# A change to a kernel

A Trainium2 kernel in raw Bass for eight cores. Each change is traced through the code before it is run; then its result is given, and at the end why.

## The inputs

From the reference program:

~~~python
D_MODEL = 1024
BATCH = 32
SEQ = 256
DEPTH = 4
DEC_BATCH = 2
DEC_SEQ = 1024
GRID_W = 64
N_MIXERS = 2
EXPAND = 2
D_INNER = EXPAND * D_MODEL
CONV_K = 31
RET_HEADS = 4
RET_DK = D_MODEL // RET_HEADS
RET_DV = D_INNER // RET_HEADS
CHUNK = 128
ROPE_BASE = 10000.0
EPS = 1e-6
N_CONV = (DEPTH + 1) // 2
N_RET = DEPTH // 2
def setup_inputs(seed: int = 0) -> dict:
    key = jax.random.key(seed)
    ks = jax.random.split(key, 24)
    f32 = jnp.float32
    nrm = lambda k, shape, s: jax.random.normal(k, shape, f32) * s
    base_decay = np.log(-np.log(1.0 - 2.0 ** (-5.0 - np.arange(RET_HEADS)))).astype(np.float32)
    return {
        "x_prompt": nrm(ks[0], (BATCH, SEQ, D_MODEL), 1.0),
        "x_sample": nrm(ks[1], (DEC_BATCH, DEC_SEQ, D_MODEL), 1.0),
        "c": nrm(ks[2], (DEC_BATCH, D_MODEL), 1.0),
        "state_ret": nrm(ks[3], (DEC_BATCH, N_RET, 2, RET_HEADS, RET_DK, RET_DV), 0.5),
        "c_ctx": nrm(ks[4], (D_MODEL,), 1.0),
        "ada_w": nrm(ks[5], (DEPTH, D_MODEL, 3 * D_MODEL), D_MODEL ** -0.5),
        "ada_b": nrm(ks[6], (DEPTH, 3 * D_MODEL), 0.01),
        "norm_g": 1.0 + nrm(ks[7], (DEPTH, D_MODEL), 0.01),
        "final_norm_g": 1.0 + nrm(ks[8], (D_MODEL,), 0.01),
        "conv_w_in": nrm(ks[9], (N_CONV, D_MODEL, 3 * D_INNER), D_MODEL ** -0.5),
        "conv_dw": nrm(ks[10], (N_CONV, CONV_K, D_INNER), CONV_K ** -0.5),
        "conv_dw_b": nrm(ks[11], (N_CONV, D_INNER), 0.01),
        "conv_ln_g": 1.0 + nrm(ks[12], (N_CONV, D_INNER), 0.01),
        "conv_ln_b": nrm(ks[13], (N_CONV, D_INNER), 0.01),
        "conv_w_out": nrm(ks[14], (N_CONV, D_INNER, D_MODEL), D_INNER ** -0.5),
        "ret_w_in": nrm(ks[15], (N_RET, D_MODEL, 2 * D_MODEL + 2 * D_INNER), D_MODEL ** -0.5),
        "ret_log_decay": jnp.asarray(base_decay)[None, None, :] + nrm(ks[16], (N_RET, 2, RET_HEADS), 0.1),
        "ret_gn_g": 1.0 + nrm(ks[17], (N_RET, D_INNER), 0.01),
        "ret_w_out": nrm(ks[18], (N_RET, D_INNER, D_MODEL), D_INNER ** -0.5),
    }
~~~

## The kernel

This version passes the check below. Parts that the changes do not touch are left out, as marked.

~~~python
import numpy as np
from contextlib import ExitStack
import concourse.bass as bass
import concourse.mybir as mybir
from concourse.bass_utils import run_bass_kernel_spmd
F32 = mybir.dt.float32
BF16 = mybir.dt.bfloat16
AF = mybir.ActivationFunctionType
ALU = mybir.AluOpType
D = 1024
DI = 2048
T = 1280
SEG = 256
NSEG = 5
KW = 31
NPH = 4
# ... lines 17 to 19 left out
SEGM = 64
H = 4
NL = 4
EPS = 1e-6
BLKS = [(0, 512), (512, 512), (1024, 256)]
BI = range(3)
UPW = NSEG * SEGW
YW = NSEG * SEGM
# ... lines 28 to 35 left out
    def mark(self, key):
        self.n += self.step
        self.table[key] = self.n
        return self.sem, self.step
    def at(self, key):
        return self.table.get(key, 0) if self.draft else self.table[key]
class Stream:
# ... lines 43 to 45 left out
    def wait_ge(self, count, key):
        v = count.at(key)
        if v > self.passed.get(count.name, 0):
            self.passed[count.name] = v
            self.e.wait_ge(count.sem, v)
class Banks:
    def __init__(self):
        self.where = {}
# ... lines 54 to 59 left out
        return self.put(key, min(ring, key=lambda b: (self.age.get(b, 0), b)))
# ... lines 61 to 63 left out
        before = self.holder.get(bank)
        self.holder[bank] = key
        self.where[key] = bank
        return bank, before
class Draft:
    def wait_ge(self, sem, v):
        return self
    def then_inc(self, sem, v):
        return self
    def matmul(self, *a, **k):
        return self
# ... lines 75 to 144 left out
def build_program():
# ... lines 146 to 150 left out
    prm_d = din("prm", [128, NPRM])
# ... lines 152 to 154 left out
    cdw_d = din("cdw", [2, 128, 64 * NTAP * NPH])
# ... lines 156 to 163 left out
    with ExitStack() as es:
        def sb(name, shape, dt):
            return es.enter_context(nc.sbuf_tensor(name, shape, dt))
        XT = sb("XT", [128, 8, T], F32)
        HT = sb("HT", [128, 8, T], BF16)
        PRM = sb("PRM", [128, NPRM], F32)
        CONDT = sb("CONDT", [128, 16], F32)
        SCT = sb("SCT", [128, 8, 2], BF16)
# ... lines 172 to 178 stand in the diff
        WB = [sb(f"WB{i}", [128, 4096], BF16) for i in range(2)]
        ADA = [sb(f"ADA{i}", [128, 8, 128], BF16) for i in range(2)]
        RSB = sb("RSB", [128, 512], F32)
        TF = [sb(f"TF{i}", [128, 512], F32) for i in range(4)]
        TB = [sb(f"TB{i}", [128, 512], BF16) for i in range(4)]
        FST = [sb(f"FST{i}", [128, 2, 512], F32) for i in range(2)]
        SMALL = sb("SMALL", [128, 64], F32)
        LG = sb("LG", [128, 24], F32)
        EPSC = sb("EPSC", [128, 1], F32)
        COLS = sb("COLS", [128, 4, 8], F32)
        ARF = sb("ARF", [128, 3584], F32)
        AR = sb("AR", [128, 38016], BF16)
        ps = [es.enter_context(nc.psum_tensor(f"ps{i}", [128, 512], F32)) for i in range(8)]
        psb = [ps[i][:].bitcast(BF16) for i in range(8)]
        PSTAT = 5
        PSTATS = (5, 4, 5)
        CONV = (0, 1, 2, 3, 4, 6, 7)
        TAIL = (0, 1, 2, 3, 6, 7)
        STEPS = [(ft, bi) for bi in BI for ft in range(8)]
        ALL = tuple(range(8))
# ... lines 199 to 208 left out
        UPF = [WB[i][:, 0:2880].rearrange("p (c f w) -> p c f w", c=2, f=NPH) for i in range(2)]
# ... lines 210 to 213 left out
        TAPS = ARF[:, 0:64 * NTAP * NPH]
# ... lines 215 to 217 left out
        V = [AR[:, i * 5120:(i + 1) * 5120].rearrange("p (t v) -> p t v", t=10) for i in range(2)]
        R1 = AR[:, 10240:15360].rearrange("p (r t) -> p r t", r=4)
        KS = AR[:, 15360:20480].rearrange("p (t w k) -> p t w k", t=10, w=2)
        ST = [AR[:, 20480 + i * 4096:24576 + i * 4096].rearrange("p (r d v) -> p r d v", r=4, d=2) for i in range(2)]
        QS = AR[:, 28672:32768].rearrange("p (r w d t) -> p r w d t", r=4, w=2, d=2)
        SG = AR[:, 32768:37888].rearrange("p (t v) -> p t v", t=10)
        PT = [x.rearrange("p (j i) -> p j i", j=2) for x in (TB[0][:], TB[1][:], TB[2][:], TB[3][:], RSB[:].bitcast(BF16)[:, 0:512])]
        COS = ARF[:, 0:1024]
        SIN = ARF[:, 1024:2048]
        DT = ARF[:, 2048:2560]
        WQ = ARF[:].bitcast(BF16)[:, 5120:5632].rearrange("p (w i) -> p w i", w=2)
        E1 = ARF[:, 2816:2944]
        E2 = ARF[:, 2944:3072]
        DIJ = ARF[:, 3072:3200]
        FS = [FST[0], FST[1]]
# ... lines 233 to 238 stand in the diff
            o, ww = POFF[name]
            return PRM[:, o + a:o + a + (ww - a if w is None else w)]
        isS = prm("isS")
        def x_done(l, kt, bi):
            return ("free", ("o", l, kt, bi) if l % 2 == 0 else ("o", l, H - 1, kt, bi))
        def rsb(l, bi):
            t0, n = BLKS[bi]
# ... lines 246 to 250 left out
        def conv_out(ct, bi):
            a, w = 128 * bi, BLKS[bi][1] // 4
            return C[:, ct, :, a:a + w]
        def by_phase(tile, bi):
            return tile[:, :BLKS[bi][1]].rearrange("p (f t) -> p f t", f=NPH)
        def chunks_of(rows):
            return rows.rearrange("p t (f m) -> p f t m", f=NPH)
        pe_done = Count(nc, "pe_done")
        act_done = Count(nc, "act_done")
        dve_done = Count(nc, "dve_done")
        pool_done = Count(nc, "pool_done")
# ... lines 262 to 275 left out
        c_in = [Count(nc, f"c_in{k}", 16) for k in range(2)]
# ... lines 277 to 279 left out
        y_out = [Count(nc, f"y_out{k}", 16) for k in range(4)]
        counts = [pe_done, act_done, dve_done, pool_done, prm_in, cond_in, *wo_in, wo3_in, *wx_in, *wg_in, *cwo_in, rope_in, taps_in, *u4_in, *c_in,
                  *x_in, *ada0_in, *wa_in, *wb_in, *ada_in, *ext_in, *st_out[0], *st_out[1], *y_out]
        banks = Banks()
        def ada_slot(l, ot):
            return ot % 4
# ... lines 286 to 295 stand in the diff
            return wx_in[ct - 2] if l == 0 and ct in (2, 3) else wa_in[ct % 2]
        def mods_after(pr, k):
            return 0 if pr == 0 and k < 3 else 2 if k == 3 and 1 <= pr <= 5 else 1
        GATES = [(ct, bi) for ct in range(12) for bi in BI] + [(ct, bi) for bi in BI for ct in range(12, 16)]
        def gate_weights(ct):
            return WA[ct // 2 % 2][:, ct % 2]
        def todo_of(l):
            return [(l, ot) for ot in range(16, 24) if l % 2 == 0] + [(l + 1, ot) for ot in range(24 if l % 2 == 0 else 16) if l < 3]
        def tensor_program(e):
            q = Stream(e)
            todo = []
            def claim(key, at=None, ring=None):
                bank, before = banks.take_of(key, ring) if at is None else banks.put(key, at)
                for c in (act_done, dve_done):
                    if ("free", before) in c.table:
                        q.wait_ge(c, ("free", before))
                return ps[bank]
            def mod_group(l, ot):
                pm = claim(("mod", l, ot), ring=ALL if l == 2 and ot < 16 else CONV if l or ot >= 16 else TAIL)
# ... lines 315 to 325 left out
            def mod_drain(k):
                for _ in range(min(k, len(todo))):
                    mod_group(*todo.pop(0))
            def rms_sum(l, kt, bi):
                n = BLKS[bi][1]
                pst = claim(("ms", l, bi), at=PSTATS[bi]) if kt == 0 else ps[PSTATS[bi]]
                q.wait_ge(pool_done, "ones")
                q.wait_ge(act_done, ("sq", l, bi, kt))
                e.matmul(pst[:, :n], lhsT=ONESD[:], rhs=TB[kt % 4][:, :n], start=(kt == 0), stop=(kt == 7)).then_inc(*pe_done.mark(("sqmm", l, bi, kt)))
# ... lines 335 to 358 left out
            def tail(l, out, last_zt=None):
                for i, (ft, bi) in enumerate(STEPS):
                    out(ft, bi)
                    if i >= 3:
                        rms_sum(l + 1, *STEPS[i - 3])
                    if i == 4 and last_zt is not None:
                        last_zt()
                for kt, bi in STEPS[-3:]:
                    rms_sum(l + 1, kt, bi)
            def conv_layer(l):
# ... lines 369 to 372 left out
                for pr in range(8):
                    if pr + 1 < 8:
                        for k in range(2):
                            for bi in BI:
                                conv_ab(l, 2 * pr + 2 + k, bi)
                            mod_drain(mods_after(pr, k))
# ... lines 379 to 403 stand in the diff
                q.wait_ge(cwo_in[ft], l)
                q.wait_ge(dve_done, ("z", l, 12, bi))
                for c in range(15):
                    if c > 12:
                        q.wait_ge(dve_done, ("z", l, c, bi))
                    e.matmul(by_phase(po, bi), lhsT=wv[:, c, :], rhs=conv_out(c, bi), start=(c == 0), stop=False)
                q.wait_ge(dve_done, ("z", l, 15, bi))
                e.matmul(by_phase(po, bi), lhsT=wv[:, 15, :], rhs=conv_out(15, bi), start=False, stop=True).then_inc(*pe_done.mark(("o", l, ft, bi)))
            def ret_qk(l, h, which, bi):
                t0, n = BLKS[bi]
                for x in range(2):
                    pq = claim(("qk", l, h, which, bi, x), ring=ALL if h else CONV)
# ... lines 416 to 421 left out
            def ret_vg(l, h, which, t):
                pv = claim(("vg", l, h, which, t), ring=ALL if (h, which) != (0, 0) else CONV)
# ... lines 424 to 428 left out
                e.matmul(pv[:], lhsT=HT[:, 7, t * 128:(t + 1) * 128], rhs=wv[:, 7, :], start=False, stop=True).then_inc(*pe_done.mark(("vg", l, h, which, t)))
# ... lines 430 to 453 left out
            def ret_kv(l, h, d, r):
                for dkt in range(2):
                    pp = claim(("kv", l, h, d, r, dkt), ring=ALL)
                    q.wait_ge(act_done, ("ks", l, h, r))
                    q.wait_ge(act_done, ("free", ("vg", l, h, 0, 2 * r + 1)))
                    e.matmul(pp[:], lhsT=KS[:, 2 * r, d, dkt * 128:(dkt + 1) * 128], rhs=V[h % 2][:, 2 * r, :], start=True, stop=False)
                    e.matmul(pp[:], lhsT=KS[:, 2 * r + 1, d, dkt * 128:(dkt + 1) * 128], rhs=V[h % 2][:, 2 * r + 1, :], start=False, stop=True).then_inc(*pe_done.mark(("kv", l, h, d, r, dkt)))
            def ret_o(l, h, r):
                for c in range(2):
# ... lines 463 to 466 left out
                    last = e.matmul(po[:], lhsT=PT[r][:, 1, c * 128:(c + 1) * 128], rhs=V[h % 2][:, 2 * r, :], start=False, stop=(r == 4))
                    if r < 4:
                        q.wait_ge(dve_done, ("qs", l, h, r))
                        for d in range(2):
                            q.wait_ge(act_done, ("st", l, h, d, r))
                            for dkt in range(2):
                                last = e.matmul(po[:], lhsT=QS[:, r, d, dkt, c * 128:(c + 1) * 128], rhs=ST[d][:, r, dkt, :], start=False, stop=(d == 1 and dkt == 1))
                    last.then_inc(*pe_done.mark(("ro", l, h, t)))
# ... lines 475 to 483 left out
            def ret_out(l, h, ft, bi):
# ... lines 485 to 488 left out
                if h < 3:
                    q.wait_ge(wo_in[ft // 2 % 2], (l, h, ft // 2))
# ... lines 491 to 496 left out
                e.matmul(pov, lhsT=w[:, 3], rhs=chunks_of(V[h % 2][:, ta:tb, 384:512]), start=False, stop=True).then_inc(*pe_done.mark(("o", l, h, ft, bi)))
            def ret_layer(l):
# ... lines 499 to 503 left out
                for h in range(H):
                    ret_kt(l, h, 0)
                    ret_kt(l, h, 3)
                    for s in range(NSEG):
# ... lines 508 to 520 left out
                        if h == H - 1:
                            mod_drain(2)
                    for r in range(NSEG):
# ... lines 524 to 535 left out
                        if h == H - 1:
                            mod_drain(1)
                mod_drain(1)
# ... lines 539 to 551 left out
        def scalar_program(e):
            q = Stream(e)
            def rms_square(l, kt, bi):
# ... lines 555 to 567 left out
                e.activation(out=TB[kt % 4][:, :n], in_=XT[:, kt, t0:t0 + n], func=AF.Square).then_inc(*act_done.mark(("sq", l, bi, kt)))
            def rms_rs(l, bi):
                n = BLKS[bi][1]
                q.wait_ge(pe_done, ("sqmm", l, bi, 7))
                q.wait_ge(pool_done, "ones")
# ... lines 573 to 575 left out
                e.activation(out=rs, in_=ps[PSTATS[bi]][:, :n], func=AF.Ln, bias=EPSC[:], scale=1.0).then_inc(*act_done.mark(("free", ("ms", l, bi))))
                q.wait_ge(act_done, ("free", ("ms", l, bi)))
                e.activation(out=rs, in_=rs, func=AF.Exp, scale=-0.5).then_inc(*act_done.mark(("rs", l, bi)))
            def rms_ht(l, kt, bi):
# ... lines 580 to 582 left out
                if l % 2 == 0:
                    to, of = HT[:, kt, t0:t0 + n], TF[kt % 4][:, :n]
                else:
                    to = chunks_of(HT[:, kt, t0:t0 + n].rearrange("p (t i) -> p t i", i=128))
                    of = TF[kt % 4][:, :n].rearrange("p (f t m) -> p f t m", t=n // 128, m=32)
                e.activation(out=to, in_=of, func=AF.Identity, bias=sh, scale=1.0).then_inc(*act_done.mark(("ht", l, bi, kt)))
# ... lines 589 to 592 left out
            def conv_sigmoid(l, ct, bi):
                n = BLKS[bi][1]
                i = AB.index((ct, bi))
# ... lines 596 to 599 left out
                if i >= 2:
                    q.wait_ge(dve_done, ("free", ("a", l) + AB[i - 2]))
                e.activation(out=SIG[i % 2][:, :n], in_=ps[banks.where[("b", l, ct, bi)]][:, :n], func=AF.Sigmoid).then_inc(*act_done.mark(("free", ("b", l, ct, bi))))
            def conv_evict(l, j, ct):
                c, sl = ct % 2, ct // 2 % 2
                for g in range(4):
                    q.wait_ge(pe_done, ("y", l, ct, g))
# ... lines 607 to 620 stand in the diff
                    if i == 1 and last_z is not None:
                        last_z()
                    if i == 11:
                        rms_rs(l + 1, 0)
                    if i >= 12 and l + 1 < NL:
                        rms_ht(l + 1, *STEPS[i - 12])
                    if i == 19:
                        rms_rs(l + 1, 1)
                if l + 1 < NL:
                    for kt in range(4, 8):
                        rms_ht(l + 1, kt, 1)
                rms_rs(l + 1, 2)
                if l + 1 < NL:
                    for kt in range(8):
                        rms_ht(l + 1, kt, 2)
            def conv_layer(l, j):
# ... lines 637 to 644 left out
                        for kt in range(8):
                            rms_ht(l, kt, 2)
                for pr in range(8):
                    if pr + 1 < 8:
                        for ct in (2 * pr + 2, 2 * pr + 3):
                            for bi in BI:
# ... lines 651 to 658 stand in the diff
                    e.activation(out=m2[:, :n], in_=m2[:, :n], func=AF.Ln).then_inc(*act_done.mark(("cln", l, bi)))
                    q.wait_ge(act_done, ("cln", l, bi))
                    e.activation(out=RS[:, BLKS[bi][0]:BLKS[bi][0] + n], in_=m2[:, :n], func=AF.Exp, scale=-0.5).then_inc(*act_done.mark(("crs", l, bi)))
                for i, (ct, bi) in enumerate(GATES):
                    t0, n = BLKS[bi]
                    q.wait_ge(pe_done, ("g", l, ct, bi))
                    if i >= 2:
                        q.wait_ge(dve_done, ("z", l) + GATES[i - 2])
                    e.activation(out=TB[2 * (i % 2)][:, :n], in_=ps[banks.where[("g", l, ct, bi)]][:, :n], func=AF.Silu).then_inc(*act_done.mark(("free", ("g", l, ct, bi))))
                    q.wait_ge(dve_done, ("t1", l, ct, bi))
                    e.activation(out=TB[2 * (i % 2) + 1][:, :n], in_=TF[i % 4][:, :n], func=AF.Silu, scale=prm("lng", j * 16 + ct, 1), bias=prm("lnb", j * 16 + ct, 1)).then_inc(*act_done.mark(("yb", l, ct, bi)))
                ret_columns(l + 1, j)
                ret_decays(l + 1, 0)
                tail(l)
            def ret_columns(l, j):
                q.wait_ge(prm_in, "prm")
                e.activation(out=LG[:, 0:8], in_=prm("ld", j * 8, 8), func=AF.Exp).then_inc(*act_done.mark(("lg0", l)))
                q.wait_ge(dve_done, ("lg", l))
                for h in range(H):
                    lgf, lgb = LG[:, h:h + 1], LG[:, 4 + h:5 + h]
                    e.activation(out=COLS[:, h, 0:1], in_=prm("c127mp"), func=AF.Exp, scale=lgf)
                    e.activation(out=COLS[:, h, 1:2], in_=prm("c255mp"), func=AF.Exp, scale=lgf)
                    e.activation(out=COLS[:, h, 2:3], in_=prm("cp"), func=AF.Exp, scale=lgb)
                    e.activation(out=COLS[:, h, 3:4], in_=prm("c128pp"), func=AF.Exp, scale=lgb)
                    e.activation(out=COLS[:, h, 4:5], in_=lgf, func=AF.Exp, scale=256.0)
                    e.activation(out=COLS[:, h, 5:6], in_=lgb, func=AF.Exp, scale=256.0).then_inc(*act_done.mark(("cols", l, h)))
            def ret_decays(l, h):
# ... lines 686 to 692 left out
                e.activation(out=E2, in_=prm("dneg"), func=AF.Exp, scale=lgb).then_inc(*act_done.mark(("e2", l, h)))
# ... lines 694 to 698 left out
                e.activation(out=WQ[:, 1, 128:256], in_=prm("row128mi"), func=AF.Exp, scale=lgb).then_inc(*act_done.mark(("decays", l, h)))
            def ret_r1(l, h, which):
                t0, n = BLKS[2]
                for x in range(2):
                    q.wait_ge(pe_done, ("qk", l, h, which, 2, x))
                    e.activation(out=R1[:, which * 2 + x, t0:t0 + n], in_=ps[banks.where[("qk", l, h, which, 2, x)]][:, :n], func=AF.Copy,
                                 scale=0.0625 if which else 1.0).then_inc(*act_done.mark(("free", ("qk", l, h, which, 2, x))))
                act_done.table[("r1", l, h, which, 2)] = act_done.n
            def ret_v(l, h, t):
# ... lines 708 to 710 left out
                e.activation(out=V[h % 2][:, t, :], in_=ps[banks.where[("vg", l, h, 0, t)]][:], func=AF.Copy).then_inc(*act_done.mark(("free", ("vg", l, h, 0, t))))
            def ret_gate(l, h, t):
# ... lines 713 to 715 left out
                e.activation(out=SG[:, t, :], in_=ps[banks.where[("vg", l, h, 1, t)]][:], func=AF.Silu).then_inc(*act_done.mark(("free", ("vg", l, h, 1, t))))
            def ret_ks(l, h, r):
# ... lines 718 to 725 left out
                e.activation(out=KS[:, 2 * r + 1, 1, :], in_=pb[:, 256:512], func=AF.Identity, scale=COLS[:, h, 3:4]).then_inc(*act_done.mark(("free", ("kt", l, h, r))))
                act_done.table[("ks", l, h, r)] = act_done.n
            def ret_state(l, h, d, r):
# ... lines 729 to 734 left out
                e.activation(out=ST[d][:, r], in_=FS[d][:], func=AF.Identity, scale=isS).then_inc(*act_done.mark(("st", l, h, d, r)))
            def ret_last_state(l, h):
                for d in range(2):
                    q.wait_ge(dve_done, ("s", l, h, d, 0 if d else 3))
                    for dkt in range(2):
# ... lines 740 to 742 left out
                        e.activation(out=FS[d][:, dkt, :], in_=ps[banks.where[k]][:], func=AF.Copy).then_inc(*act_done.mark(("free", k)))
                    act_done.table[("s", l, h, d, 4)] = act_done.n
            def ret_sqrt(l, h, r):
# ... lines 746 to 748 left out
                e.activation(out=SMALL[:, b0 + 16:b0 + 18], in_=mv[:, :, 1], func=AF.Sqrt, bias=EPSC[:], scale=1.0).then_inc(*act_done.mark(("sd", l, h, r)))
            def ret_scale(l, h, r):
                b0 = ((h * NSEG + r) % 2) * 32
                for c in range(2):
                    q.wait_ge(dve_done, ("rsd", l, h, r))
                    e.activation(out=SG[:, 2 * r + c, :], in_=TF[2 + c][:], func=AF.Identity, scale=SMALL[:, b0 + 16 + c:b0 + 17 + c]).then_inc(*act_done.mark(("sgo", l, h, 2 * r + c)))
            def ret_z(l, h, r, j):
# ... lines 756 to 759 left out
                e.activation(out=V[h % 2][:, 2 * r:2 * r + 2, 384:512], in_=pb[:, :, 384:512], func=AF.Identity, scale=prm("gng", j * 16 + h * 4 + 3, 1)).then_inc(*act_done.mark(("free", ("zt", l, h, r))))
# ... lines 761 to 813 left out
        def vector_program(e):
            q = Stream(e)
            todo = []
            def pbank(key):
                return ps[banks.where[key]]
            def mod_add(l, ot):
                q.wait_ge(pe_done, ("mod", l, ot))
                e.tensor_tensor(out=MODS[l][:, ot, :], in0=pbank(("mod", l, ot))[:, 0:2], in1=prm("adab", l * 24 + ot, 1).broadcast_to([128, 2]), op=ALU.add).then_inc(*dve_done.mark(("free", ("mod", l, ot))))
                if l > 0 and ot == (23 if l % 2 else 15):
                    q.wait_ge(dve_done, ("free", ("mod", l, ot)))
                    e.tensor_scalar(out=GMS[l][:], in0=MODS[l][:, 8:16, :], scalar1=1.0, scalar2=None, op0=ALU.add).then_inc(*dve_done.mark(("gm1", l)))
                    q.wait_ge(dve_done, ("gm1", l))
                    e.tensor_tensor(out=GMS[l][:], in0=GMS[l][:], in1=prm("ng", l * 8, 8).unsqueeze(2).broadcast_to([128, 8, 2]), op=ALU.mult).then_inc(*dve_done.mark(("gm", l)))
            def first_scale(kt):
                q.wait_ge(dve_done, ("free", ("mod", 0, 8 + kt)))
                e.scalar_tensor_tensor(out=GMS[0][:, kt, :], in0=MODS[0][:, 8 + kt, :], scalar=1.0, in1=prm("ng", kt, 1).broadcast_to([128, 2]), op0=ALU.add, op1=ALU.mult).then_inc(*dve_done.mark(("gm", 0, kt)))
            def mod_drain(k):
                for _ in range(min(k, len(todo))):
                    mod_add(*todo.pop(0))
            def rms_scale(l, kt, bi):
# ... lines 834 to 848 left out
                e.scalar_tensor_tensor(out=TF[kt % 4][:, :n], in0=XT[:, kt, t0:t0 + n], scalar=g, in1=rsb(l, bi), op0=ALU.mult, op1=ALU.mult).then_inc(*dve_done.mark(("xn", l, bi, kt)))
            def conv_band(l, ct, g):
# ... lines 851 to 855 left out
                e.tensor_tensor(out=DGM[ct % 2][:, g].rearrange("p j (f c) -> p (j f) c", c=32), in0=ID32[:].unsqueeze(1).broadcast_to([128, 36, 32]),
                                in1=w.unsqueeze(2).broadcast_to([128, 36, 32]), op=ALU.mult).then_inc(*dve_done.mark(("dg", l, ct, g)))
            def conv_u(l, ct, bi):
                n = BLKS[bi][1]
                c, sl = ct % 2, ct // 2 % 2
                i = AB.index((ct, bi))
                q.wait_ge(pe_done, ("a", l, ct, bi))
                q.wait_ge(act_done, ("free", ("b", l, ct, bi)))
                if ct >= 4:
                    q.wait_ge(u4_in[sl], ("u4", l, ct // 2 - 2))
                to = UP[sl][:, c, :, segments(bi), LPAD:LPAD + SEGM]
                a = pbank(("a", l, ct, bi))[:, :n].rearrange("p (f s m) -> p f s m", f=NPH, m=SEGM)
                b = SIG[i % 2][:, :n].rearrange("p (f s m) -> p f s m", f=NPH, m=SEGM)
                e.tensor_tensor(out=to, in0=a, in1=b, op=ALU.mult).then_inc(*dve_done.mark(("free", ("a", l, ct, bi))))
            def conv_pads(l, ct):
                u = UP[ct // 2 % 2][:, ct % 2]
# ... lines 872 to 894 stand in the diff
                e.tensor_scalar(out=m2[:, :n], in0=m2[:, :n], scalar1=0.0, scalar2=EPS, op0=ALU.max, op1=ALU.add).then_inc(*dve_done.mark(("cvar", l, bi)))
# ... lines 896 to 901 stand in the diff
                i = GATES.index((ct, bi))
                q.wait_ge(act_done, ("yb", l, ct, bi))
                e.tensor_tensor(out=conv_out(ct, bi), in0=by_phase(TB[2 * (i % 2) + 1], bi), in1=by_phase(TB[2 * (i % 2)], bi), op=ALU.mult).then_inc(*dve_done.mark(("z", l, ct, bi)))
            def out_add(l, key, ft, bi):
                t0, n = BLKS[bi]
                q.wait_ge(pe_done, key)
                e.scalar_tensor_tensor(out=XT[:, ft, t0:t0 + n], in0=pbank(key)[:, :n], scalar=MODS[l][:, 16 + ft, cond_of(bi):cond_of(bi) + 1], in1=XT[:, ft, t0:t0 + n], op0=ALU.mult, op1=ALU.add).then_inc(*dve_done.mark(("free", key)))
            def tail(l, add):
                for i, (ft, bi) in enumerate(STEPS):
                    add(ft, bi)
                    if i >= 12:
                        rms_scale(l + 1, *STEPS[i - 12])
                for kt, bi in STEPS[12:]:
                    rms_scale(l + 1, kt, bi)
            def conv_layer(l, j):
                if l > 0:
                    q.wait_ge(pe_done, ("zt", l - 1, H - 1, 4))
                q.wait_ge(pool_done, ("up0", l))
# ... lines 920 to 929 left out
                for pr in range(7):
                    for k in range(2):
                        ct = 2 * pr + 2 + k
                        for bi in BI:
                            conv_u(l, ct, bi)
                        conv_pads(l, ct)
                        mod_drain(mods_after(pr, k))
# ... lines 937 to 946 stand in the diff
                conv_var(l, 2)
                conv_shift(l, 1)
                conv_shift(l, 2)
                for i, (ct, bi) in enumerate(GATES):
                    t0, n = BLKS[bi]
                    if i >= 4:
                        q.wait_ge(act_done, ("yb", l) + GATES[i - 4])
                    q.wait_ge(dve_done, ("nmr", l, 2))
                    e.tensor_tensor(out=by_phase(TF[i % 4], bi), in0=conv_out(ct, bi), in1=by_phase(RS[:, t0:t0 + n], bi), op=ALU.mult).then_inc(*dve_done.mark(("t0", l, ct, bi)))
                    q.wait_ge(dve_done, ("t0", l, ct, bi))
                    e.tensor_tensor(out=TF[i % 4][:, :n], in0=TF[i % 4][:, :n], in1=NMR[:, t0:t0 + n], op=ALU.add).then_inc(*dve_done.mark(("t1", l, ct, bi)))
                    if i >= 1:
                        conv_z(l, *GATES[i - 1])
# ... lines 960 to 963 left out
                tail(l, lambda ft, bi: out_add(l, ("o", l, ft, bi), ft, bi))
            def ret_columns(l):
                q.wait_ge(act_done, ("lg0", l))
                e.tensor_scalar(out=LG[:, 16:24], in0=LG[:, 0:8], scalar1=1.0, scalar2=None, op0=ALU.mult).then_inc(*dve_done.mark(("lg2", l)))
                q.wait_ge(dve_done, ("lg2", l))
                e.tensor_scalar(out=LG[:, 0:8], in0=LG[:, 16:24], scalar1=-1.0, scalar2=None, op0=ALU.mult)
                e.tensor_scalar(out=LG[:, 8:16], in0=LG[:, 16:24], scalar1=-128.0, scalar2=None, op0=ALU.mult)
                e.tensor_tensor(out=DIJ, in0=prm("dpos"), in1=prm("dneg"), op=ALU.subtract).then_inc(*dve_done.mark(("lg", l)))
                for h in range(H):
                    q.wait_ge(act_done, ("cols", l, h))
                    e.tensor_scalar(out=COLS[:, h, 4:6], in0=COLS[:, h, 4:6], scalar1=isS, scalar2=None, op0=ALU.mult).then_inc(*dve_done.mark(("colsS", l, h)))
            def ret_decays(l, h):
                q.wait_ge(act_done, ("e2", l, h))
                e.tensor_tensor(out=E1, in0=E1, in1=prm("mge"), op=ALU.mult)
                e.tensor_tensor(out=E2, in0=E2, in1=prm("mle"), op=ALU.mult).then_inc(*dve_done.mark(("m2", l, h)))
# ... lines 979 to 982 left out
                e.tensor_tensor(out=DT[:, 256:384], in0=E1, in1=E2, op=ALU.add).then_inc(*dve_done.mark(("dt", l, h)))
            def ret_rope(l, h, which, bi):
# ... lines 985 to 995 left out
                for y, (a, b) in enumerate(((k1, k2), (k2, k1))):
                    e.scalar_tensor_tensor(out=TF[0][:, :n], in0=pbank(a)[:, :n], scalar=ks, in1=COS[:, t0:t0 + n], op0=ALU.mult, op1=ALU.mult).then_inc(*dve_done.mark((m, y, 0)))
                    e.scalar_tensor_tensor(out=TF[1][:, :n], in0=pbank(b)[:, :n], scalar=ks, in1=SIN[:, t0:t0 + n], op0=ALU.mult, op1=ALU.mult).then_inc(*dve_done.mark((m, y, 1)))
                    q.wait_ge(dve_done, (m, y, 1))
                    e.tensor_tensor(out=R1[:, which * 2 + y, t0:t0 + n], in0=TF[0][:, :n], in1=TF[1][:, :n], op=ALU.add if y else ALU.subtract).then_inc(*dve_done.mark((m, y, 2)))
# ... lines 1001 to 1003 left out
            def ret_pt(l, h, r):
# ... lines 1005 to 1011 left out
                e.tensor_tensor(out=PT[r].rearrange("p j i -> p (j i)"), in0=pbank(("sc", l, h, r))[:], in1=DT, op=ALU.mult).then_inc(*dve_done.mark(("pt", l, h, r)))
                dve_done.table[("free", ("sc", l, h, r))] = dve_done.n
            def ret_qs(l, h, r):
# ... lines 1015 to 1020 left out
                e.tensor_tensor(out=QS[:, r, 1], in0=qv, in1=WQ[:, 1].unsqueeze(1).broadcast_to([128, 2, 256]), op=ALU.mult).then_inc(*dve_done.mark(("qs", l, h, r)))
            def ret_state(l, h, d, r):
# ... lines 1023 to 1026 left out
                for dkt in range(2):
                    k = ("kv", l, h, d, r, dkt)
                    q.wait_ge(pe_done, k)
                    if not first:
                        q.wait_ge(st_out[d][dkt], (l, h, before))
                        q.wait_ge(dve_done, ("free", ("kv", l, h, d, before, dkt)))
                    e.scalar_tensor_tensor(out=FS[d][:, dkt, :], in0=FS[d][:, dkt, :], scalar=COLS[:, h, 4 + d:5 + d], in1=pbank(k)[:], op0=ALU.mult, op1=ALU.add).then_inc(*dve_done.mark(("free", k)))
                dve_done.table[("s", l, h, d, r)] = dve_done.n
            def ret_norm(l, h, r):
# ... lines 1036 to 1039 left out
                for c in range(2):
                    q.wait_ge(pe_done, ("ro", l, h, 2 * r + c))
                    e.bn_stats(out=st6[c], in_=pbank(("ro", l, h, 2 * r + c))[:]).then_inc(*dve_done.mark(("bs6", l, h, r, c)))
# ... lines 1043 to 1045 left out
                for c in range(2):
# ... lines 1047 to 1051 left out
                    q.wait_ge(act_done, ("free", ("vg", l, h, 1, t)))
                    q.wait_ge(dve_done, ("mv", l, h, r))
                    e.scalar_tensor_tensor(out=TF[2 + c][:], in0=pbank(("ro", l, h, t))[:], scalar=mv[c][:, 0:1], in1=SG[:, t, :], op0=ALU.subtract, op1=ALU.mult).then_inc(*dve_done.mark(("free", ("ro", l, h, t))))
                q.wait_ge(act_done, ("sd", l, h, r))
                e.reciprocal(out=sd, in_=sd).then_inc(*dve_done.mark(("rsd", l, h, r)))
            def ret_layer(l):
# ... lines 1058 to 1060 left out
                for h in range(H):
                    for s in range(NSEG):
                        if s > 0 and h in (1, 2):
                            for ft in (2 * s - 2, 2 * s - 1):
                                for bi in BI:
                                    out_add(l, ("o", l, h - 1, ft, bi), ft, bi)
# ... lines 1067 to 1071 left out
                        if h == H - 1:
                            mod_drain(2)
                    for r in range(NSEG):
# ... lines 1075 to 1078 left out
                            for which, bi in QKS[r]:
                                if bi < 2:
                                    ret_rope(l, h + 1, which, bi)
                        else:
                            for ft in OUTS[r]:
                                for bi in BI:
                                    out_add(l, ("o", l, h - 1, ft, bi), ft, bi)
# ... lines 1086 to 1091 stand in the diff
            for kt in range(8):
                mod_add(0, 8 + kt)
                first_scale(kt)
                mod_add(0, kt)
                rms_scale(0, kt, 0)
            for l in range(NL):
                todo.extend(todo_of(l))
# ... lines 1099 to 1102 left out
        def gpsimd_program(e):
# ... lines 1104 to 1121 left out
            def mod_drain(k):
                for _ in range(min(k, len(todo))):
                    mod_load(*todo.pop(0))
# ... lines 1125 to 1136 left out
            def conv_layer(l, j):
# ... lines 1138 to 1147 left out
                e.memset(WB[1][:, 0:2880], 0.0).then_inc(*pool_done.mark(("up0", l)))
                if l > 0:
                    mod_drain(4)
                    conv_wab(l, j, 2)
                    conv_wab(l, j, 3)
                for pr in range(8):
                    for k in range(2):
                        if pr < 6:
                            conv_wab(l, j, 2 * pr + 4 + k)
                        if pr < 7:
                            mod_drain(mods_after(pr, k))
                    if (l, pr) == (0, 0):
                        mod_drain(4)
                    for k in range(2):
                        mod_drain(mods_after(pr, 2 + k))
# ... lines 1163 to 1166 left out
            def conv_wo(l, j, ft):
                q.wait_ge(pe_done, ("y", l, 15, 3))
                if ft == 7:
                    q.wait_ge(c_in[0], ("c", l, 6))
                e.dma_start(out=CWO[ft], in_=cwout_d[j, ft], max_dma_last_dim=4096).then_inc(*cwo_in[ft].mark(l))
# ... lines 1172 to 1194 left out
            def ret_layer(l, j):
# ... lines 1196 to 1209 left out
                mod_drain(14)
                for c in (2, 3):
                    ret_wo(l, j, 2, c)
                    mod_drain(1)
                q.wait_ge(pe_done, ("sc", l, 3, 4))
                q.wait_ge(dve_done, ("qs", l, 3, 2))
# ... lines 1216 to 1223 stand in the diff
            for l in range(NL):
                todo.extend(todo_of(l))
                if l % 2 == 0:
                    conv_layer(l, l // 2)
                else:
                    ret_layer(l, l // 2)
        def sync_program(e):
# ... lines 1231 to 1236 left out
            def conv_layer(l, j):
# ... lines 1238 to 1242 left out
                for pr in range(9):
                    sl = pr % 2
                    if pr < 8:
                        for ct in (2 * pr, 2 * pr + 1):
                            q.wait_ge(dve_done, ("pads", l, ct))
                            q.wait_ge(dve_done, ("free", ("a", l, ct, 2)))
                        if pr >= 2:
                            q.wait_ge(pe_done, ("y", l, 2 * pr - 3, 3))
                        for g in range(4):
                            for f in range(NPH):
                                e.dma_start(out=U4F[sl][32 * f:32 * f + 32, :, g, :], in_=UPF[sl][32 * g:32 * g + 32, :, f, :]).then_inc(*u4_in[sl].mark(("u4", l, pr)))
# ... lines 1254 to 1260 stand in the diff
                q.wait_ge(dve_done, ("t1", l - 1, 15, 2))
                q.wait_ge(pe_done, ("g", l - 1, 0, 0))
                e.dma_start(out=ARF[:, 0:2048], in_=rope_d.rearrange("p a t -> p (a t)")).then_inc(*rope_in.mark(l))
                for h in range(H):
                    for d in (1, 0):
                        if h > 0:
                            for dkt in range(2):
                                q.wait_ge(st_out[d][dkt], (l, h - 1, 4))
                        e.dma_start(out=FST[d][:], in_=ext_d[j, d, h].rearrange("(t p) v -> p t v", p=128)).then_inc(*ext_in[d].mark((l, h)))
# ... lines 1270 to 1272 left out
            e.dma_start(out=PRM[:], in_=prm_d[:]).then_inc(*prm_in.mark("prm"))
            e.dma_start(out=CONDT[:], in_=cond_d[:]).then_inc(*cond_in.mark("cond"))
            for bi, (t0, n) in enumerate(BLKS):
# ... lines 1276 to 1283 left out
            for bi, (t0, n) in enumerate(BLKS):
                for kt in range(8):
                    q.wait_ge(dve_done, ("xn", NL, bi, kt))
                    e.dma_start(out=yT_v[:, kt, t0:t0 + n], in_=TF[kt % 4][:, :n]).then_inc(*y_out[kt % 4].mark((bi, kt)))
# ... lines 1288 to 1372 left out
~~~

## The check

Each version is built for the chip and then run in the instruction-level simulator with its race detector on. The run must end, and the outputs must be finite and agree with the reference within bounds. A version can fail by a data race, a semaphore race, a deadlock, NaN or inf, wrong values, a read of memory that it has not written, or a refusal by the build. The simulator fills memory that was never written with NaN and refuses most reads of bytes that still belong to an earlier tile.

## Change 1, to the kernel above

~~~diff
--- before.py
+++ after.py
@@ -172,7 +172,7 @@
         IDB = sb("IDB", [128, 128], BF16)
         ID32 = sb("ID32", [128, 32], BF16)
         ONESD = sb("ONESD", [128, 128], BF16)
-        ONESI = sb("ONESI", [128, 128], BF16)
+        ONESI = sb("ONESI", [128, 4, 128], BF16)
         MODS = [sb(f"MOD{i}", [128, 24, 2], F32) for i in range(NL)]
         GMS = [sb(f"GM{i}", [128, 8, 2], F32) for i in range(NL)]
         WA = [sb(f"WA{i}", [128, 2, 8, 128], BF16) for i in range(2)]
@@ -233,6 +233,7 @@
         WO3 = AR[:, 10240:14336].rearrange("p (c n) -> p c n", c=4)
         CADA = [ADA[0][:], ADA[1][:]] + [FST[i][:].rearrange("p d v -> p (d v)").bitcast(BF16)[:, k * 1024:(k + 1) * 1024].rearrange("p (k m) -> p k m", k=8) for i in range(1) for k in range(2)]
         WADA = [WB[0][:, k * 1024:(k + 1) * 1024].rearrange("p (k m) -> p k m", k=8) for k in range(4)]
+        PARTS = [FST[1][:].rearrange("p d v -> p (d v)").bitcast(BF16)[:, i * 320:(i + 1) * 320] for i in range(4)]
         SIG = [FST[1][:, i, :] for i in range(2)]
         WO = [ADA[i][:].rearrange("p k m -> p (k m)").rearrange("p (c n) -> p c n", c=4) for i in range(2)]
         def prm(name, a=0, w=None):
@@ -286,10 +287,7 @@
         def ada_tile(l, ot):
             return (WADA if l == 2 and ot < 16 else CADA)[ada_slot(l, ot)]
         PAIR0 = [(ct, bi) for bi in BI for ct in range(2)]
-        SUMS = [(bi, ct) for cts in (range(12), range(12, 16)) for bi in BI for ct in cts]
         AB = PAIR0 + [(ct, bi) for ct in range(2, 16) for bi in BI]
-        def sq_done(l, i):
-            return (dve_done if i % 2 else act_done), ("csq", l) + SUMS[i]
         def ab_weights(l, ct, w):
             return CADA[2 * (ct - 2) + w] if l == 0 and ct in (2, 3) else WA[ct % 2][:, w]
         def ab_in(l, ct):
@@ -379,25 +377,29 @@
                     for k in range(2):
                         conv_dw(l, 2 * pr + k)
                         mod_drain(mods_after(pr, 2 + k))
-                for bi in BI:
-                    claim(("mean", l, bi), ring=CONV)
-                    claim(("c2", l, bi), ring=CONV)
-                for i, (bi, ct) in enumerate(SUMS):
-                    n = BLKS[bi][1]
-                    p1, p2 = ps[banks.where[("mean", l, bi)]], ps[banks.where[("c2", l, bi)]]
-                    for k in range(2):
-                        q.wait_ge(c_in[k], ("c", l, (4 if ct < 12 else 6) + k))
-                    e.matmul(by_phase(p1, bi), lhsT=ONESI[:], rhs=conv_out(ct, bi), start=(ct == 0), stop=(ct == 15)).then_inc(*pe_done.mark(("meanmm", l, bi, ct)))
-                    q.wait_ge(*sq_done(l, i))
-                    e.matmul(p2[:, :n], lhsT=ONESI[:], rhs=TB[i % 4][:, :n], start=(ct == 0), stop=(ct == 15)).then_inc(*pe_done.mark(("csqmm", l, i)))
-                for ct, bi in GATES:
+                conv_gates(l, GATES[:3])
+                conv_sums(l)
+                conv_gates(l, GATES[3:])
+                tail(l, lambda ft, bi: conv_o(l, ft, bi))
+            def conv_gates(l, tiles):
+                for ct, bi in tiles:
                     t0, n = BLKS[bi]
                     pg = claim(("g", l, ct, bi), ring=CONV)
                     q.wait_ge(wg_in[ct % 4], ("g", l, ct))
                     for kt in range(7):
                         e.matmul(pg[:, :n], lhsT=gate_weights(ct)[:, kt, :], rhs=HT[:, kt, t0:t0 + n], start=(kt == 0), stop=False)
                     e.matmul(pg[:, :n], lhsT=gate_weights(ct)[:, 7, :], rhs=HT[:, 7, t0:t0 + n], start=False, stop=True).then_inc(*pe_done.mark(("g", l, ct, bi)))
-                tail(l, lambda ft, bi: conv_o(l, ft, bi))
+            def conv_sums(l):
+                for bi, (t0, n) in enumerate(BLKS):
+                    w = n // 4
+                    for x, name in enumerate(("mean", "c2")):
+                        pv = claim((name, l, bi), ring=ALL)
+                        q.wait_ge(dve_done, "onesi")
+                        q.wait_ge(dve_done, ("low", l, x))
+                        for f in range(NPH):
+                            e.matmul(pv[:, f * w:(f + 1) * w], lhsT=ONESI[:, f], rhs=PARTS[2 * x][:, 128 * bi:128 * bi + w], start=True, stop=False)
+                            last = e.matmul(pv[:, f * w:(f + 1) * w], lhsT=ONESI[:, f], rhs=PARTS[2 * x + 1][:, 128 * bi:128 * bi + w], start=False, stop=True)
+                        last.then_inc(*pe_done.mark((name, l, bi)))
             def conv_o(l, ft, bi):
                 wv = CWO[ft].rearrange("p (c m) -> p c m", c=16)
                 po = claim(("o", l, ft, bi), ring=TAIL)
@@ -607,14 +609,11 @@
                     if ct >= 4:
                         q.wait_ge(c_in[sl], ("c", l, ct // 2 - 2))
                     e.activation(out=Y4[sl][:, c, g, :], in_=ps[banks.where[("y", l, ct, g)]][:, :YW], func=AF.Identity,
+                                 bias=prm("dwb", j * 64 + ct * 4 + g, 1), scale=1.0).then_inc(*act_done.mark(("y4", l, ct, g)))
+                    if ct > 0:
+                        q.wait_ge(dve_done, ("sumsq", l, ct - 1, g))
+                    e.activation(out=TB[g][:, :YW], in_=ps[banks.where[("y", l, ct, g)]][:, :YW], func=AF.Square,
                                  bias=prm("dwb", j * 64 + ct * 4 + g, 1), scale=1.0).then_inc(*act_done.mark(("free", ("y", l, ct, g))))
-            def conv_square(l, i):
-                bi, ct = SUMS[i]
-                for k in range(2):
-                    q.wait_ge(c_in[k], ("c", l, (4 if ct < 12 else 6) + k))
-                if i >= 4:
-                    q.wait_ge(pe_done, ("csqmm", l, i - 4))
-                e.activation(out=by_phase(TB[i % 4], bi), in_=conv_out(ct, bi), func=AF.Square).then_inc(*act_done.mark(("csq", l, bi, ct)))
             def tail(l, last_z=None):
                 for i, (kt, bi) in enumerate(STEPS):
                     rms_square(l + 1, kt, bi)
@@ -651,8 +650,6 @@
                                 conv_sigmoid(l, ct, bi)
                     for ct in (2 * pr, 2 * pr + 1):
                         conv_evict(l, j, ct)
-                for i in range(0, 48, 2):
-                    conv_square(l, i)
                 for bi, (t0, n) in enumerate(BLKS):
                     q.wait_ge(dve_done, ("cvar", l, bi))
                     m2 = TF[2 * (bi % 2) + 1]
@@ -872,23 +869,46 @@
                 q.wait_ge(dve_done, ("free", ("a", l, ct, 1)))
                 e.tensor_scalar(out=u[:, :, 1:4, 0:LPAD], in0=u[:, :, 0:3, SEGM:SEGM + LPAD], scalar1=isS, scalar2=None, op0=ALU.mult)
                 e.tensor_scalar(out=u[:, :, 0:3, SEGM + LPAD:SEGW], in0=u[:, :, 1:4, LPAD:2 * LPAD], scalar1=isS, scalar2=None, op0=ALU.mult).then_inc(*dve_done.mark(("pads", l, ct)))
-            def conv_square(l, i):
-                bi, ct = SUMS[i]
-                for k in range(2):
-                    q.wait_ge(c_in[k], ("c", l, (4 if ct < 12 else 6) + k))
-                if i >= 4:
-                    q.wait_ge(pe_done, ("csqmm", l, i - 4))
-                e.tensor_tensor(out=by_phase(TB[i % 4], bi), in0=conv_out(ct, bi), in1=conv_out(ct, bi), op=ALU.mult).then_inc(*dve_done.mark(("csq", l, bi, ct)))
+            def conv_total(l, j, ct, g):
+                acc = TF[g % 2][:, :YW]
+                y = pbank(("y", l, ct, g))[:, :YW]
+                bias = prm("dwb", j * 64 + ct * 4 + g, 1)
+                q.wait_ge(act_done, ("free", ("y", l, ct, g)))
+                if ct == 0 and g < 2:
+                    e.tensor_scalar(out=acc, in0=y, scalar1=bias, scalar2=None, op0=ALU.add).then_inc(*dve_done.mark(("free", ("y", l, ct, g))))
+                else:
+                    q.wait_ge(dve_done, ("free", ("y", l, ct, g - 2) if g > 1 else ("y", l, ct - 1, g + 2)))
+                    e.scalar_tensor_tensor(out=acc, in0=y, scalar=bias, in1=acc, op0=ALU.add, op1=ALU.add).then_inc(*dve_done.mark(("free", ("y", l, ct, g))))
+            def conv_total_sq(l, ct, g):
+                acc = TF[2 + g % 2][:, :YW]
+                q.wait_ge(act_done, ("free", ("y", l, ct, g)))
+                if ct == 0 and g < 2:
+                    e.tensor_copy(out=acc, in_=TB[g][:, :YW]).then_inc(*dve_done.mark(("sumsq", l, ct, g)))
+                else:
+                    q.wait_ge(dve_done, ("sumsq", l, ct, g - 2) if g > 1 else ("sumsq", l, ct - 1, g + 2))
+                    e.tensor_tensor(out=acc, in0=TB[g][:, :YW], in1=acc, op=ALU.add).then_inc(*dve_done.mark(("sumsq", l, ct, g)))
+            def conv_halves(l):
+                for x, key in enumerate(("y", "sumsq")):
+                    a, b = TF[2 * x][:, :YW], TF[2 * x + 1][:, :YW]
+                    hi, lo = PARTS[2 * x], PARTS[2 * x + 1]
+                    q.wait_ge(dve_done, ("sumsq", l, 15, 3))
+                    q.wait_ge(dve_done, ("free", ("a", l, 15, 2)))
+                    e.tensor_tensor(out=a, in0=a, in1=b, op=ALU.add).then_inc(*dve_done.mark(("total", l, x)))
+                    q.wait_ge(dve_done, ("total", l, x))
+                    e.tensor_copy(out=hi, in_=a).then_inc(*dve_done.mark(("high", l, x)))
+                    q.wait_ge(dve_done, ("high", l, x))
+                    e.tensor_tensor(out=lo, in0=a, in1=hi, op=ALU.subtract).then_inc(*dve_done.mark(("low", l, x)))
             def conv_var(l, bi):
                 t0, n = BLKS[bi]
                 mu, m2 = TF[2 * (bi % 2)], TF[2 * (bi % 2) + 1]
-                q.wait_ge(pe_done, ("meanmm", l, bi, 15))
+                q.wait_ge(pe_done, ("mean", l, bi))
+                q.wait_ge(dve_done, ("low", l, 1))
                 if bi == 2:
                     q.wait_ge(dve_done, ("nmr", l, 0))
                 e.tensor_copy(out=mu[:, :n], in_=pbank(("mean", l, bi))[:, :n]).then_inc(*dve_done.mark(("free", ("mean", l, bi))))
                 q.wait_ge(dve_done, ("free", ("mean", l, bi)))
                 e.tensor_tensor(out=m2[:, :n], in0=mu[:, :n], in1=mu[:, :n], op=ALU.mult).then_inc(*dve_done.mark(("mu2", l, bi)))
-                q.wait_ge(pe_done, ("csqmm", l, SUMS.index((bi, 15))))
+                q.wait_ge(pe_done, ("c2", l, bi))
                 q.wait_ge(dve_done, ("mu2", l, bi))
                 e.tensor_tensor(out=m2[:, :n], in0=pbank(("c2", l, bi))[:, :n], in1=m2[:, :n], op=ALU.subtract).then_inc(*dve_done.mark(("free", ("c2", l, bi))))
                 q.wait_ge(dve_done, ("free", ("c2", l, bi)))
@@ -896,6 +916,9 @@
             def conv_shift(l, bi):
                 t0, n = BLKS[bi]
                 q.wait_ge(act_done, ("crs", l, bi))
+                if bi == 2:
+                    for k in range(2):
+                        q.wait_ge(c_in[k], ("c", l, 6 + k))
                 e.scalar_tensor_tensor(out=NMR[:, t0:t0 + n], in0=TF[2 * (bi % 2)][:, :n], scalar=-1.0, in1=RS[:, t0:t0 + n], op0=ALU.mult, op1=ALU.mult).then_inc(*dve_done.mark(("nmr", l, bi)))
             def conv_z(l, ct, bi):
                 t0, n = BLKS[bi]
@@ -937,10 +960,15 @@
                     for k in range(2):
                         for g in range(4):
                             conv_band(l, 2 * pr + 2 + k, g)
+                            conv_total(l, j, 2 * pr + k, g)
+                            conv_total_sq(l, 2 * pr + k, g)
                         mod_drain(mods_after(pr, 2 + k))
-                mod_drain(2)
-                for i in range(1, 48, 2):
-                    conv_square(l, i)
+                for ct in (14, 15):
+                    for g in range(4):
+                        conv_total(l, j, ct, g)
+                        conv_total_sq(l, ct, g)
+                    mod_drain(1)
+                conv_halves(l)
                 conv_var(l, 0)
                 conv_var(l, 1)
                 conv_shift(l, 0)
@@ -1086,6 +1114,11 @@
                             mod_drain(1)
                 mod_drain(1)
                 tail(l, lambda ft, bi: out_add(l, ("o", l, H - 1, ft, bi), ft, bi))
+            e.memset(ONESI[:], 0.0).then_inc(*dve_done.mark("zeros"))
+            q.wait_ge(dve_done, "zeros")
+            for f in range(3):
+                e.memset(ONESI[32 * f:32 * f + 32, f], 1.0 / DI)
+            e.memset(ONESI[96:128, 3], 1.0 / DI).then_inc(*dve_done.mark("onesi"))
             q.wait_ge(prm_in, "prm")
             e.tensor_copy(out=IDB[:], in_=prm("ident")).then_inc(*dve_done.mark("idb"))
             e.tensor_copy(out=ID32[:], in_=prm("id32")).then_inc(*dve_done.mark("id32"))
@@ -1216,8 +1249,7 @@
                 e.dma_start(out=WO3.rearrange("p c n -> p (c n)"), in_=rwout_d[j, 3], max_dma_last_dim=4096).then_inc(*wo3_in.mark(l))
                 mod_drain(6)
             e.memset(ONESD[:], 1.0 / D)
-            e.memset(EPSC[:], EPS)
-            e.memset(ONESI[:], 1.0 / DI).then_inc(*pool_done.mark("ones"))
+            e.memset(EPSC[:], EPS).then_inc(*pool_done.mark("ones"))
             for k in range(4):
                 for o in (8 + 2 * k, 2 * k):
                     e.dma_start(out=ADA0[:, o:o + 2], in_=adaw_d[0, o:o + 2].rearrange("o p x -> p o x")).then_inc(*ada0_in[k].mark("w"))
@@ -1254,7 +1286,7 @@
                     if pr >= 1:
                         c0, s0 = 2 * pr - 2, (pr - 1) % 2
                         for g in range(4):
-                            q.wait_ge(act_done, ("free", ("y", l, c0 + 1, g)))
+                            q.wait_ge(act_done, ("y4", l, c0 + 1, g))
                             for f in range(NPH):
                                 e.dma_start(out=C[32 * g:32 * g + 32, c0:c0 + 2, f, :], in_=Y4[s0][32 * f:32 * f + 32, :, g, :]).then_inc(*c_in[s0].mark(("c", l, pr - 1)))
             def ret_layer(l, j):
~~~

### Trace

1. Diff, in order.
 - ONESI becomes [128, 4, 128] BF16, one mask per phase f.
 - PARTS: four 320-wide BF16 views in FST[1], the bytes behind SIG.
 - SUMS and sq_done go.
 - PE: the 96 sum matmuls over C become `conv_gates(l, GATES[:3])`, `conv_sums(l)` (claims with ring=ALL), then the other gates.
 - ACT: conv_evict marks "y4", then squares the same bank into TB[g] and marks "free"; conv_square goes.
 - DVE: conv_total, conv_total_sq and conv_halves use TF[0..3]; conv_var waits on new keys; conv_shift gains c_in waits.
 - DVE writes ONESI; Pool's memset of it goes and "ones" moves to EPSC.
 - Sync waits on "y4".

2. ONESI. A full memset to 0.0 marks "zeros", and that is waited on. Partitions 0, 32 and 64 then take masks 0..2, and 96..127 take mask 3, marked "onesi". PE waits on `"onesi"`. Nothing else printed reads ONESI. ONESD and EPSC still precede the increment of "ones" on Pool. This closes.

3. Indices of the sums. YW = 5*64 = 320. For bi = 0, 1, 2, w is 128, 128, 64 and the columns of PARTS are 0..127, 128..255, 256..319. The output goes to pv[:, f*w:(f+1)*w], at most 512 fp32, one bank. Each f runs start then stop before the next f starts. The Trainium skill's PSUM page says a start clears bits over the whole bank, not data, so completed slices keep their values. Numerically sound.

4. Could DVE and ACT meet in a y bank? ACT reads it twice; the Square marks `("free", ("y", l, ct, g))`, and conv_total waits for that on act_done before reading. The key is now marked on dve_done too, and claim loops over `(act_done, dve_done)`, so a reuse waits for both readers. Ordered.

5. TB[g] as a square buffer. For ct = 0 there is no wait, but ACT has already waited for PE's y(0, g), which follows the earlier PE reads of TB. For ct = 1, g = 0 it waits for sumsq(0, 0); for ct = 15, for sumsq(14, g). The gates write TB after ACT's wait on cvar(l, 2), which follows sumsq(15, 3) on DVE. No overwrite.

6. TF accumulators. ct 0: g = 0 and 1 initialise TF[0] and TF[1]; g = 2 waits for free y(0, 0); ct 1, g = 0 waits for free y(0, 2). The squares in TF[2] and TF[3] follow the same chain. The first write follows an act_done count past the earlier rms_ht reads. conv_halves waits for sumsq(15, 3), and conv_var waits for low(l, 1) before overwriting TF[0]. Every accumulator has a writer first.

7. PARTS against SIG and FST[1]. conv_halves waits for free a(15, 2), the last SIG read. The later ext DMA waits for t1(l-1, 15, 2), which lies behind nmr(2), hence behind the sum matmuls. CADA takes FST[0] only.

8. Main loop order. PE in trip pr does ab(2pr+2, 2pr+3), then dw(2pr), dw(2pr+1). DVE does conv_u of 2pr+2, 2pr+3, then band and totals of 2pr, 2pr+1. evict(2pr+1, g) needs sumsq(2pr, g), issued in the k = 0 loop. At pr = 7 PE drains one mod after each dw, and DVE drains one after each of ct 14 and 15. The orders agree; no cycle here.

9. c_in waits. PE's and the squares' waits are gone; conv_shift(2) now waits for ("c", l, 6) on c_in[0] and ("c", l, 7) on c_in[1]. t0 waits for nmr(l, 2) before reading conv_out. conv_o waits on z. Y4 reuse keeps its `ct >= 4` wait, and sync's y4 wait covers the Identity write. Closed.

10. Can all banks of the tail be held at once? PE claims, in order:
 - g(0,0), g(0,1), g(0,2): three banks of CONV = (0,1,2,3,4,6,7).
 - mean0, c2_0, mean1, c2_1, mean2, c2_2: six from ALL, eight banks.
 That is nine claims on eight banks, so the ninth takes one still in use by these claims.

11. Which one? `min(ring, key=lambda b: (self.age.get(b, 0), b))` takes the lowest age. The lines that set age are left out; the name and the choice of the minimum read as oldest claim first, and releases are not known where PE claims. Bank 5 is outside CONV and was last claimed for ms or for an earlier layer's work, so it is the oldest: mean0 takes bank 5. c2_0, mean1, c2_1 and mean2 take the four CONV banks that the gates did not. For c2_2 the oldest claim of all eight is then g(0,0)'s.

12. What frees g(0,0)? claim makes PE wait for `("free", ("g", l, 0, 0))`, which ACT marks on the Silu of gate 0. Before the loop over GATES, ACT runs `for bi, (t0, n) in enumerate(BLKS)` with `q.wait_ge(dve_done, ("cvar", l, bi))` for all three bi. cvar(l, 2) follows, in conv_var(l, 2), `q.wait_ge(pe_done, ("c2", l, bi))`. PE marks ("c2", l, 2) only after the blocked claim. The cycle is PE c2_2 → ACT Silu 0 → DVE cvar(2) → PE c2_2.

13. Could another party break it? DVE frees mean0, c2_0, mean1, c2_1 and mean2, but that does not release the chosen bank. Bank choice is fixed when the program is written, so timing cannot change it. In the old order the sums were claimed before any gate, so their holders never depended on a gate's Silu. The cycle is already met at l = 0.

14. Weighing. Data ordering, masks and accumulators held in steps 2 to 9. The one fault is the ninth claim. It does not depend on schedule, given an age by claim order; an age kept otherwise, in the lines left out, could pick mean0's bank and escape. The forecast is a hang in the first conv layer, with PE waiting at the claim for c2 of block 2.

Verdict before the run: it deadlocks (chance of passing: 14 in 100).

### Result

The version deadlocked.

~~~text
DeadlockException: Deadlock detected!
simulate(): machine quiescent with 5 timeline(s) still parked — deadlock:
  Core 0: PE waits for ACT, ACT waits for DVE, DVE waits for PE.
  Core 0: PE is stuck at I-2218 (EventSemaphore, just before kernel.py:400): act_done (Sem101) is 235 and must be >= 238. ACT I-11767 (Activation, kernel.py:656) would add 1, but comes 1 instruction after I-11766, where ACT is stuck; 1081 more instructions would add to it.
  Core 0: ACT is stuck at I-11766 (EventSemaphore, just before kernel.py:656): dve_done (Sem102) is 359 and must be >= 361. DVE I-15251 (TensorTensor, kernel.py:913) would add 1, but comes 2 instructions after I-15249, where DVE is stuck; 1656 more instructions would add to it.
  Core 0: DVE is stuck at I-15249 (EventSemaphore, just before kernel.py:913): pe_done (Sem100) is 240 and must be >= 241. PE I-2226 (Matmult, kernel.py:401) would add 1, but comes 8 instructions after I-2218, where PE is stuck; 1259 more instructions would add to it.
  Core 0: PL is stuck at I-19042 (EventSemaphore, just before kernel.py:1169): pe_done (Sem100) is 240 and must be >= 244. PE I-2226 (Matmult, kernel.py:401) would add 1, but comes 8 instructions after I-2218, where PE is stuck; 1259 more instructions would add to it.
  Core 0: SP is stuck at I-19697 (EventSemaphore, just before kernel.py:1295): dve_done (Sem102) is 359 and must be >= 505. DVE I-15251 (TensorTensor, kernel.py:913) would add 1, but comes 2 instructions after I-15249, where DVE is stuck; 1656 more instructions would add to it.
~~~

## Trying a fix

Steps 10 to 12 found this cycle. PE stops at line 400 at act_done 235 of 238. ACT stops before line 656, dve_done 359 of 361; DVE stops before line 913, pe_done 240 of 241, c2 of block 2. Only two gate tiles fit before six sums.

~~~diff
--- before.py
+++ after.py
@@ -378,7 +378,7 @@
                         conv_dw(l, 2 * pr + k)
                         mod_drain(mods_after(pr, 2 + k))
-                conv_gates(l, GATES[:3])
+                conv_gates(l, GATES[:2])
                 conv_sums(l)
-                conv_gates(l, GATES[3:])
+                conv_gates(l, GATES[2:])
                 tail(l, lambda ft, bi: conv_o(l, ft, bi))
             def conv_gates(l, tiles):
~~~

Two gates and six sums make eight claims on eight banks, so oldest-first choice reuses no gate's bank before c2 of block 2 is marked. The third gate then may wait for Silu 0, which no longer depends on later PE work. The age rule is partly left out. The main new risk is a hidden race in left-out placements: RS is now written without the former c_in waits, and would race if it shared bytes with Y4. Chance of passing: 82 in 100.

The patched version passed the check.

The run confirms that two gate tiles before the six sums end the hang, and that the forecast race on RS, a guess at left-out placements, was not found; the patched version was not run on a chip. The patch cures the fault. It gives up one thing: the gate tile (0, 2) no longer stands ahead of the sums. The printed lines show no second place to mend.

## Why change 1 failed

The rule comes from `claim`: a PSUM bank taken again makes PE wait for `("free", before)`, so the release of that bank must not need anything that PE does later. Before the change all six sum banks were claimed ahead of the first gate, so no sum claim could wait for a Silu.

A chip would hang as well: the waits are semaphore waits in each engine's own instruction stream, and the hang-debugging page of the Trainium skill names an unsatisfiable set of waits as a usual cause of a hang.

The trace in hindsight. Steps 10 to 13 decided it, and the message confirms the ring of PE, ACT and DVE.

Step 11 guessed how age is set, since those lines are left out. The count that PE needs settles where the claim waits: ACT stands at 235 with cln and crs of block 2 still to mark, then the first Silu, so 236, 237 and 238. That is gate (0, 0), and steps 11 and 12 stand.

Step 8 has one index wrong, without effect on the verdict: DVE's `conv_band(l, 2 * pr + 2 + k, g)` makes the bands of 2pr+2 and 2pr+3, and only the totals are of 2pr and 2pr+1.

The first run stopped too early to test the data ordering of steps 2 to 9 in full. The patched version ran to its end with the race detector on and passed, which agrees with the conclusions of those steps.

To carry over. When a change moves PSUM claims ahead of others, count both groups of claims against the number of banks, and follow what the release of each reused bank itself waits for.
